# A change to a kernel

A Trainium2 kernel in Tile. Each change is traced through the code before it is run; then its result is given, and at the end why.

## The reference

~~~python
import numpy as np
def setup_inputs():
    batch, seq, d_model, r = 16, 512, 768, 16
    return {
        "x": np.random.randn(batch, seq, d_model).astype(np.float32),
        "A": np.random.randn(d_model, r).astype(np.float32) * 0.1,
        "B": np.random.randn(r, d_model).astype(np.float32) * 0.1,
        "scale": 0.5,
    }
def reference(x: np.ndarray, A: np.ndarray, B: np.ndarray, scale: float) -> np.ndarray:
    lora = np.matmul(np.matmul(x, A), B)
    return (x + scale * lora).astype(np.float32)
import numpy as _np_drawn
_drawn = setup_inputs
def setup_inputs():
    _np_drawn.random.seed(5108608)
    return _drawn()
~~~

## The kernel

This version passes the check below.

~~~python
from contextlib import ExitStack
import concourse.bass as bass
import concourse.tile as tile
from concourse import bass_utils, mybir
from concourse.bass import ds, ts
from concourse._compat import with_exitstack
MM_DT = mybir.dt.float16
PARTS = [8, 8, 16, 16, 16]
GROUP = 8
SUB = 4
APART = 4
SETS, SET = 3, 4
@with_exitstack
def kernel_body(
    ctx: ExitStack,
    tc: tile.TileContext,
    x: bass.AP,
    A: bass.AP,
    B: bass.AP,
    scale: bass.AP,
    out: bass.AP,
):
    nc = tc.nc
    fp32 = mybir.dt.float32
    P = 128
    Q = 32
    NQ = P // Q
    x2 = x.flatten_outer_dims()
    out2 = out.flatten_outer_dims()
    T, D = x2.shape
    R = A.shape[1]
    NC = D // 64
    NG = sum(PARTS) // GROUP
    PAIRS = GROUP // 2
    assert sum(PARTS) * P == T and NG * GROUP == sum(PARTS)
    sc = float(scale)
    def sb(name, shape, dtype):
        return nc.alloc_sbuf_tensor(name, shape, dtype).ap()
    def ps(name, shape):
        return nc.alloc_psum_tensor(name, shape, fp32).ap()
    ROOM = sum(PARTS[:-1])
    x_all = sb("x_sb", [P, ROOM, D], fp32)
    a_rows = sb("a_rows", [P, 64 * R], fp32)
    a_t = sb("a_t", [P, 2, R, Q], fp32)
    w_one = sb("w_one", [Q, NC, 2, R], MM_DT)
    b_rows = sb("b_rows", [P, D], fp32)
    b_half = sb("b_half", [P, D], MM_DT)
    pick = sb("pick", [P, NQ, Q], MM_DT)
    w_bd = sb("w_bd", [P, NC, 2, P], MM_DT)
    b_mm = sb("b_mm", [P, D], MM_DT)
    xn = sb("xn", [P, GROUP, D], MM_DT)
    xt = sb("xt", [P, GROUP, D], MM_DT)
    y_bd = sb("y_bd", [P, GROUP, P], MM_DT)
    lora = [ps(f"lora_ps{i}", [P, 2, D]) for i in range(2)]
    y_ps = ps("ps_yt", [P, GROUP, Q])
    sems = []
    def sem(name):
        sems.append(nc.alloc_semaphore(name))
        return sems[-1]
    parts = []
    where = []
    tok = 0
    for i, S in enumerate(PARTS):
        parts.append(tok)
        where += [(i, s) for s in range(S)]
        tok += S * P
    def memory(t2, i, s, n):
        S = PARTS[i]
        return t2[ds(parts[i], S * P), :].rearrange("(p s) d -> p s d", s=S)[:, ds(s, n), :]
    def held(i, s, n):
        return tiles(where.index((i, s)), n)
    def tiles(t, n):
        return x_all[:, ds(t % ROOM, n), :]
    LOADS = [
        (0, 0, 2), (0, 2, 6), (1, 0, 8), (2, 0, 8), (2, 8, 8), (3, 0, 16), (4, 0, 8), (4, 8, 8)
    ]
    s_load = [sem(f"s_load{k}") for k in range(len(LOADS))]
    def load_of(t):
        i, s = where[t]
        return next(k for k, ld in enumerate(LOADS) if ld[0] == i and ld[1] <= s < ld[1] + ld[2])
    assert SETS * SET == NC
    s_a, s_b = sem("s_a"), sem("s_b")
    s_ready, s_brows, s_pick = sem("s_ready"), sem("s_brows"), sem("s_pick")
    s_w, s_bh, s_bp, s_bm = sem("s_w"), sem("s_bh"), sem("s_bp"), sem("s_bm")
    s_first, s_narrow, s_turned, s_taken = sem("s_first"), sem("s_narrow"), sem("s_turned"), sem("s_taken")
    s_y, s_spread, s_lora = sem("s_y"), sem("s_spread"), sem("s_lora")
    s_free = [sem(f"s_free{p}") for p in range(PAIRS)]
    s_out0, s_out1, s_raise = sem("s_out0"), sem("s_out1"), sem("s_raise")
    s_sum, s_out = sem("s_sum"), sem("s_out")
    MMS = 2 * NC
    STORES = [(0, 0, 8), (1, 0, 8), (2, 0, 16), (3, 0, 16), (4, 0, 16)]
    STORED = [where.index((i, s + n - 1)) // GROUP for i, s, n in STORES]
    section = ExitStack()
    section.enter_context(tc.tile_critical(no_gpsimd_drain=True))
    def on_sync(e):
        def load(k):
            ld = LOADS[k]
            e.dma_start(out=held(*ld), in_=memory(x2, *ld)).then_inc(s_load[k], 16)
        def summed(k):
            e.wait_ge(s_sum, k + 1)
            if STORED[k] + 1 < NG:
                e.sem_inc(s_free[PAIRS - 1], 1)
        def store(k, done):
            st = STORES[k]
            e.dma_start(out=memory(out2, *st), in_=held(*st)).then_inc(done, 16)
        load(0)
        load(1)
        e.wait_ge(s_ready, 1)
        blocks = A.rearrange("(c e) r -> c (e r)", e=64)
        for c in range(SETS):
            e.dma_start(
                out=a_rows[c : SET * SET : SET, :], in_=blocks[ds(c * SET, SET), :]
            ).then_inc(s_a, 16)
        e.wait_ge(s_brows, 1)
        e.dma_start(out=b_rows[0 : R * APART : APART, :], in_=B).then_inc(s_b, 16)
        for k in range(2, len(LOADS) - 2):
            load(k)
        for p in range(2, PAIRS):
            e.sem_inc(s_free[p], 1)
        summed(0)
        summed(1)
        e.wait_ge(s_lora, 2 * PAIRS + 2)
        store(0, s_out0)
        store(1, s_out1)
        e.wait_ge(s_out0, 16)
        load(len(LOADS) - 2)
        e.wait_ge(s_out1, 16)
        load(len(LOADS) - 1)
        for k in range(2, len(STORES)):
            summed(k)
            if k == 2:
                e.wait_ge(s_raise, 6)
            store(k, s_out)
    here = set()
    def narrowed(e, copy, g, first, n=SUB):
        t = g * GROUP + first
        for k in dict.fromkeys(load_of(t + k) for k in range(n)):
            if (e, k) not in here:
                here.add((e, k))
                e.wait_ge(s_load[k], 16)
        if g:
            e.wait_ge(s_taken, g)
        ins = copy(out=xn[:, ds(first, n), :], in_=tiles(t, n))
        ins.then_inc(s_narrow if g else s_first if first else s_a, 1)
    def on_gpsimd(e):
        e.memset(a_rows[0:Q], 0.0).then_inc(s_ready, 1)
        e.memset(b_rows, 0.0).then_inc(s_brows, 1)
        e.memset(pick, 0.0).then_inc(s_pick, 1)
        e.memset(w_bd.rearrange("p c k m -> p (c k m)").bitcast(fp32), 0.0)
        e.memset(y_bd.rearrange("p s m -> p (s m)").bitcast(fp32), 0.0).then_inc(s_ready, 1)
        e.wait_ge(s_pick, 1)
        e.affine_select(
            out=pick, in_=pick, compare_op=mybir.AluOpType.not_equal, fill=1.0, base=0,
            pattern=[[0, NQ], [-APART, Q]], channel_multiplier=1,
        ).then_inc(s_pick, 1)
        narrowed(e, e.tensor_copy, 0, 0, SUB // 2)
        e.wait_ge(s_pick, 2)
        e.wait_ge(s_b, 16)
        e.tensor_copy(out=b_half, in_=b_rows).then_inc(s_bh, 1)
        e.wait_ge(s_ready, 3)
        e.tensor_copy(
            out=w_one.rearrange("i (c e) k r -> i c e (k r)", c=SETS),
            in_=a_t[0:Q].rearrange("i k r (e c) -> i c e (k r)", c=SET)[:, 0:SETS, 0:SET, :],
        ).then_inc(s_w, 1)
        e.wait_ge(s_w, 1)
        for b in range(NQ):
            e.tensor_copy(
                out=w_bd[ds(b * Q, Q), :, :, ds(b * Q, R)], in_=w_one
            ).then_inc(s_w, 1)
            e.wait_ge(s_w, b + 2)
        for g in range(1, NG):
            narrowed(e, e.tensor_copy, g, SUB)
    def on_scalar(e):
        narrowed(e, e.copy, 0, SUB // 2, SUB // 2)
        narrowed(e, e.copy, 0, SUB)
        e.wait_ge(s_bp, 1)
        e.copy(out=b_mm, in_=lora[0][:, 0, :]).then_inc(s_bm, 1)
        for g in range(NG):
            if g + 1 < NG:
                narrowed(e, e.copy, g + 1, 0)
            e.wait_ge(s_y, g + 1)
            for b in range(NQ):
                q = ds(b * Q, Q)
                last = e.mul(out=y_bd[q, :, q], in_=y_ps[q, :, :], mul=sc)
            last.then_inc(s_spread, 1)
    def on_vector(e):
        e.wait_ge(s_a, SETS * 16 + 1)
        e.transpose(
            out=a_t[0:Q].rearrange("i k r c -> i (k r) c"),
            in_=a_rows[0:Q].rearrange("c (i k r) -> c (k r) i", k=2, r=R),
        ).then_inc(s_ready, 1)
        def turned(first, n):
            ts = [v[:, ds(first, n), :].bitcast(fp32) for v in (xt, xn)]
            return e.transpose(out=ts[0], in_=ts[1])
        def summed(g, p):
            xs = tiles(g * GROUP + 2 * p, 2)
            e.wait_ge(s_lora, g * PAIRS + p + 1)
            ins = e.tensor_tensor(out=xs, in0=xs, in1=lora[p % 2], op=mybir.AluOpType.add)
            if p + 1 == PAIRS and g in STORED:
                ins.then_inc(s_sum, 1)
            elif g + 1 < NG or p + 2 < PAIRS:
                ins.then_inc(s_free[p], 1)
        for h in range(2):
            e.wait_ge(s_first, h + 1)
            ins = turned(h * SUB, SUB)
        ins.then_inc(s_turned, 1)
        for g in range(NG):
            if g + 1 < NG:
                e.wait_ge(s_y, g + 1)
                e.wait_ge(s_narrow, 2 * (g + 1))
                turned(0, GROUP).then_inc(s_turned, 1)
            for p in range(PAIRS):
                summed(g, p)
    def on_tensor(e):
        xv = xt.rearrange("p s (c j k) -> p s c j k", c=NC, k=2)
        def projected(first, last):
            for m in range(first, last):
                c, k = divmod(m, 2)
                mm = e.matmul(
                    y_ps, w_bd[:, c, k, :], xv[:, :, c, :, k],
                    start=(m == 0), stop=(m == MMS - 1),
                )
                if m == 0:
                    mm.then_inc(s_turned, -1)
                if m == 1:
                    mm.then_inc(s_taken, 1)
                if m == MMS - 1:
                    mm.then_inc(s_y, 1)
        def raised(p):
            if p == 0:
                e.wait_ge(s_spread, 1)
            free = s_free[(p + 2) % PAIRS]
            e.wait_ge(free, 1)
            t = lora[p % 2]
            mms = []
            for k in range(2):
                for n0, w in ((0, 512), (512, 256)) if k == 0 else ((0, 256), (256, 512)):
                    mms.append(e.matmul(
                        t[:, k, ds(n0, w)], y_bd[:, 2 * p + k, :], b_mm[:, ds(n0, w)],
                        start=True, stop=True,
                    ))
            if p == 0:
                mms[0].then_inc(s_raise, 1)
                mms[2].then_inc(s_spread, -1)
            mms[1].then_inc(free, -1)
            mms[-1].then_inc(s_lora, 1)
        e.wait_ge(s_pick, 2)
        e.wait_ge(s_bh, 1)
        for n0, w in ((0, 512), (512, 256)):
            last = e.matmul(
                lora[0][:, 0, ds(n0, w)], pick.rearrange("p b r -> p (b r)"),
                b_half[:, ds(n0, w)], start=True, stop=True,
            )
        last.then_inc(s_bp, 1)
        e.wait_ge(s_w, 1 + NQ)
        e.wait_ge(s_turned, 1)
        projected(0, MMS)
        e.wait_ge(s_bm, 1)
        with e.Fori(0, NG - 1):
            raised(0)
            raised(1)
            e.wait_ge(s_turned, 1)
            projected(0, MMS // 2)
            raised(2)
            raised(3)
            projected(MMS // 2, MMS)
        for p in range(PAIRS):
            raised(p)
    on_sync(nc.sync)
    on_gpsimd(nc.gpsimd)
    on_scalar(nc.scalar)
    on_vector(nc.vector)
    on_tensor(nc.tensor)
    nums = [s.num for s in sems]
    assert nums == list(range(nums[0], nums[0] + len(nums))) and sems[-2:] == [s_sum, s_out]
    nc.gpsimd.wait_ge(s_sum, len(STORED))
    nc.gpsimd.sem_clear(range(nums[0], s_sum.num))
    nc.gpsimd.wait_ge(s_out, (len(STORES) - 2) * 16)
    nc.gpsimd.sem_clear(range(s_sum.num, s_out.num + 1))
    section.close()
_INS = ['x', 'A', 'B', 'scale']
_OUTS = [((16, 512, 768), 'float32')]
_NUMBERS = {'scale': 0.5}
def kernel(**inputs):
    import numpy as _np
    import concourse.bacc as _bacc
    import concourse.tile as _tile
    from concourse import mybir as _mybir
    from concourse.bass_utils import run_bass_kernel_spmd as _run
    nc = _bacc.Bacc("TRN2", target_bir_lowering=False, num_devices=1)
    arrays, args = {}, []
    for name in _INS:
        if name in _NUMBERS:
            args.append(_NUMBERS[name])
            continue
        a = _np.ascontiguousarray(inputs[name])
        if a.dtype.kind in "iu":
            a = a.astype(_np.int64)
        arrays[f"in_{name}_dram"] = a
        args.append(nc.dram_tensor(f"in_{name}_dram", a.shape, _mybir.dt.from_np(a.dtype), kind="ExternalInput").ap())
    for i, (shape, dtype) in enumerate(_OUTS):
        dt = _mybir.dt.from_np(_np.dtype(dtype))
        args.append(nc.dram_tensor(f"out_{i}_dram", shape, dt, kind="ExternalOutput").ap())
    with _tile.TileContext(nc) as tc:
        kernel_body(tc, *args)
    r = _run(nc, [arrays], core_ids=[0])
    got = tuple(r.results[0][f"out_{i}_dram"] for i in range(len(_OUTS)))
    return got[0]
~~~

## The check

Each version is built for the chip and then run in the instruction-level simulator with its race detector on. The run must end, and the outputs must be finite and agree with the reference within bounds. A version can fail by a data race, a semaphore race, a deadlock, NaN or inf, wrong values, a read of memory that it has not written, or a refusal by the build. The simulator fills memory that was never written with NaN and refuses most reads of bytes that still belong to an earlier tile. Tile gives a tile its slot at its first write; tiles of one tag take their slots in the order in which the code first writes them, while other ready work may be reordered; a deadlock over slots is found when the kernel is built. The race detector takes semaphore waits and drains, with what follows from them, as order. Queue order serves between TensorE's matmuls and transposes, except in the row-tile case below; on another engine it does not order a compute instruction's write after an earlier compute instruction's read, whatever the distance. It also counts as data races, when nothing orders them, two engines on one PSUM bank and 32-partition quadrant, reads included; two matmuls from different row tiles of one tiling mode into one bank and quadrant; and two Pool instructions in which different Q7 cores both read or both write the same 16 partitions, the cores being counted from each operand's start partition. A wait on an engine's compute instruction covers its earlier compute instructions. Most reads of SBUF or PSUM bytes last written under another tensor's name are refused, padding included.

## Change 1, to the kernel above

~~~diff
--- before.py
+++ after.py
@@ -90,6 +90,10 @@
     MMS = 2 * NC
     STORES = [(0, 0, 8), (1, 0, 8), (2, 0, 16), (3, 0, 16), (4, 0, 16)]
     STORED = [where.index((i, s + n - 1)) // GROUP for i, s, n in STORES]
+    def load(e, k):
+        ld = LOADS[k]
+        return e.dma_start(out=held(*ld), in_=memory(x2, *ld))
+    load(nc.sync, 0)
     section = ExitStack()
     section.enter_context(tc.tile_critical(no_gpsimd_drain=True))
     def on_sync(e):
@@ -103,7 +107,6 @@
         def store(k, done):
             st = STORES[k]
             e.dma_start(out=memory(out2, *st), in_=held(*st)).then_inc(done, 16)
-        load(0)
         load(1)
         e.wait_ge(s_ready, 1)
         blocks = A.rearrange("(c e) r -> c (e r)", e=64)
~~~

### Trace

1. The diff, hunk by hunk.
 - Hunk 1 adds `def load(e, k)` at the level of `kernel_body`. It builds the same `dma_start` from `x2` to `held(*ld)` and returns it. The hunk then calls `load(nc.sync, 0)` before `section.enter_context(tc.tile_critical(...))`. It touches `x_all` and the DRAM `x`; no semaphore is named.
 - Hunk 2 removes `load(0)` from `on_sync`. It touches `s_load[0]` and the order of the sync queue.

2. Names. `on_sync` still has its own `def load(k)`, which shadows the outer two-argument one inside that function. So `load(1)`, `load(k)` for k = 2..5, `load(len(LOADS) - 2)` and `load(len(LOADS) - 1)` resolve to the local function, each with one argument. The outer call passes `nc.sync` and 0. `held`, `memory`, `LOADS`, `where` and `x_all` are all defined above the new call. No name error follows.

3. The operand of the moved DMA. `LOADS[0]` is `(0, 0, 2)`, and `held(0, 0, 2)` is `tiles(0, 2)`, which is `x_all[:, 0:2, :]`, shape [128, 2, 768] fp32. `memory(x2, 0, 0, 2)` takes rows 0..1023 viewed as 128 × 8 × 768 and keeps s = 0..1. The shapes agree, the dtype is fp32 on both sides, and sync may issue a plain load. It is the same transfer as before, so its legality is unchanged.

4. Does anything else write or read these bytes early? Slots 0..1 of `x_all` are next read by the narrowing copy on gpsimd, then read and written by the vector add. They are then stored by `store(0, s_out0)` and refilled by the load of part 4, because `t % ROOM` with ROOM = 48 wraps tile 48 onto slot 0. The refill stands after `e.wait_ge(s_out0, 16)`. The load is outside the critical section, so any completion tracking on it is Tile's own. How the entry of the section waits for it is not printed. That question is about data order and is separate from the next step.

5. Who increments `s_load[0]`? The list is made by `s_load = [sem(f"s_load{k}") for k in range(len(LOADS))]`, giving eight semaphores. The only increment in the code is `.then_inc(s_load[k], 16)` inside the local `load(k)`. After the change the local `load` runs for k = 1, then `range(2, len(LOADS) - 2)` = 2..5, then 6 and 7. Index 0 is absent. The outer `load` ends at `return e.dma_start(...)`, and the call `load(nc.sync, 0)` drops the returned instruction without a `then_inc`. So `s_load[0]` stays at 0 throughout. Semaphores Tile makes for a DMA it schedules are its own; no line attaches the kernel's `s_load0` to it.

6. Does anything wait on `s_load[0]`? In `narrowed`, the indices come from `dict.fromkeys(load_of(t + k) for k in range(n))`, and each key (e, k) not yet in `here` issues `e.wait_ge(s_load[k], 16)`. `here = set()` starts empty and is not seeded with index 0.
 - gpsimd: `narrowed(e, e.tensor_copy, 0, 0, SUB // 2)` gives t = 0, n = 2. `where[0]` = (0, 0) and `where[1]` = (0, 1), both in load 0. The queue gets `wait_ge(s_load[0], 16)`.
 - scalar: first = 2, n = 2 and first = 4, n = 4 both fall in load 1, so its wait is on `s_load[1]`, which does reach 16.
 - Later groups: t = 8 onward fall in loads 2..7.
 So exactly one wait, on gpsimd, needs the missing increment.

7. Follow it. gpsimd runs the memsets and the `affine_select`, so `s_ready` reaches 2 and `s_pick` 2, then stops at `s_load[0]` ≥ 16 with value 0. Its copy would have raised `s_a` by 1. `on_vector` begins with `wait_ge(s_a, SETS * 16 + 1)` = 49; the three A loads give 48, so vector stops. `s_bh` stays at 0, so tensor stops before the B matmuls; scalar stops at `s_bp`. Sync stops in `summed(0)` on `s_sum` ≥ 1. Nothing left can raise `s_load[0]`.

8. Other candidates. No space growth, no new PSUM access, no wrong values reached, because no output is stored before the stop. The final `sem_clear` is behind `wait_ge(s_sum, 5)` on the same stuck queue. Whether Tile's ordering of the early load would suffice is moot: the wait cannot be met on any schedule. The forecast is a hang on gpsimd's first narrowing copy.

Verdict before the run: it deadlocks (chance of passing: 3 in 100).

### Result

The version deadlocked.

~~~text
DeadlockException: Deadlock detected!
simulate(): machine quiescent with 14 timeline(s) still parked — deadlock:
  The program has branches, so an instruction said to be still to come may never run.
  Core 0: PL is stuck at I-101 (TensorCopy, kernel.py:146): s_load0 (Sem100) is 0 and must be >= 16. Nothing found on this core adds to it.
  Core 0: DVE is stuck at I-202 (StreamTranspose, kernel.py:191): s_a (Sem108) is 48 and must be >= 49. PL I-101 (TensorCopy, kernel.py:146) would add 1, but PL is stuck at it.
  Core 0: PE is stuck at I-294 (Matmult, kernel.py:253): s_bh (Sem114) is 0 and must be >= 1. PL I-104 (TensorCopy, kernel.py:162) would add 1, but comes 2 instructions after I-101, where PL is stuck.
  Core 0: ACT is stuck at I-140 (TensorCopy, kern
~~~

## Trying a fix

Steps 5 to 7 already found this fault: the hoisted `load(nc.sync, 0)` posts nothing to `s_load0`, so PL I-101 waits for 16 at 0. DVE's `s_a` at 48 and PE's `s_bh` at 0 follow. The message is cut at ACT. Sync must post the 16 inside the section, once its entry has ordered the load.

~~~diff
--- before.py
+++ after.py
@@ -108,4 +108,5 @@
             st = STORES[k]
             e.dma_start(out=memory(out2, *st), in_=held(*st)).then_inc(done, 16)
+        e.sem_inc(s_load[0], 16)
         load(1)
         e.wait_ge(s_ready, 1)
~~~

The load stays outside the section, where Tile owns its completion. The post of 16 meets the only wait on `s_load0`, and the final clear still covers that semaphore. The post proves the data landed only if Tile holds sync at the section's entry until the load completes. That is likely, because the section uses `x_all`, but unprinted. If Tile does not, a data race on slots 0 and 1 shows next. Chance of passing: 66 in 100.

The patched version passed the check.

The run confirms that the 16 releases the Pool wait, and no race on the early load was reported; the patched version was not run on a chip. The patch cures the fault and keeps the load hoisted. It guessed that the section's entry holds sync until the data has landed; no run isolates that. "Sync must post the 16" is too strong: the wait needs 16 from some ordered source. No other printed place needs mending.

## Why change 1 failed

The rule comes from the code: a wait needs an increment on the same semaphore, and an order that Tile keeps for its own DMA adds nothing to one that the kernel allocated. Before the change the local `load(0)` carried `.then_inc(s_load[k], 16)`, so the count came with the data. A chip would hang too: the Trainium skill's page on debugging hangs names unsatisfiable semaphore waits as a cause.

The trace in hindsight. The trace's forecast was right. Steps 5 and 6 decided it, and both hold: load 0 lost its only `then_inc`, while gpsimd's first narrowing copy still waits on `s_load[0]`.

Step 4 left open how the section's entry waits for the early DMA, which is not printed. The first result did not reach that question. The patched version passed with the race detector on, so the early load is ordered before its readers there; whether sync's post or each engine's own entry supplies that order is not shown.

To carry over. When a DMA is moved out of a hand-synchronised section, check that another ordered increment replaces its `then_inc`, or that every wait on that semaphore, including those reached through a helper such as `narrowed`, goes too while something else still orders the data before its readers.
